# A change to a kernel

A Trainium2 kernel in raw Bass for eight cores. Each change is traced through the code before it is run; then its result is given, and at the end why.

## The inputs

From the reference program:

~~~python
D_MODEL = 1024
BATCH = 2
SEQ = 8192
DEPTH = 1
CHUNK = 64
N_LEFT_CHUNKS = 8
BAND = (N_LEFT_CHUNKS + 1) * CHUNK
MIX_WIDTH = D_MODEL
CONV_WIDTH = MIX_WIDTH // 2
ATTN_WIDTH = MIX_WIDTH - CONV_WIDTH
HEAD_DIM = 64
N_HEADS = ATTN_WIDTH // HEAD_DIM
CONV_KERNEL = 31
MAX_REL = 128
D_FF = 2816
FFN_CONV_KERNEL = 3
IN_COLS = 2 * CONV_WIDTH + 3 * ATTN_WIDTH
EPS = 1e-6
NEG_INF = -1e30
kernel_name = "chunk_causal_conformer_hybrid_block"
def setup_inputs(seed: int = 0) -> dict:
    key = jax.random.key(seed)
    ks = jax.random.split(key, 20)
    L = DEPTH
    nrm = jax.random.normal
    f32 = jnp.float32
    return {
        "x": nrm(ks[0], (BATCH, SEQ, D_MODEL), f32),
        "norm_mix_pre": 1.0 + 0.05 * nrm(ks[1], (L, D_MODEL), f32),
        "w_in": nrm(ks[2], (L, D_MODEL, IN_COLS), f32) * D_MODEL ** -0.5,
        "conv_dw_w": nrm(ks[3], (L, CONV_KERNEL, CONV_WIDTH), f32) * CONV_KERNEL ** -0.5,
        "conv_dw_b": 0.01 * nrm(ks[4], (L, CONV_WIDTH), f32),
        "conv_ln_g": 1.0 + 0.05 * nrm(ks[5], (L, CONV_WIDTH), f32),
        "conv_ln_b": 0.01 * nrm(ks[6], (L, CONV_WIDTH), f32),
        "rel_bias": 0.5 * nrm(ks[7], (L, N_HEADS, 2 * MAX_REL + 1), f32),
        "w_out": nrm(ks[8], (L, MIX_WIDTH, D_MODEL), f32) * MIX_WIDTH ** -0.5,
        "norm_mix_post": 1.0 + 0.05 * nrm(ks[9], (L, D_MODEL), f32),
        "norm_ffn_pre": 1.0 + 0.05 * nrm(ks[10], (L, D_MODEL), f32),
        "w_up": nrm(ks[11], (L, D_MODEL, 2 * D_FF), f32) * D_MODEL ** -0.5,
        "ffn_dw_w": nrm(ks[12], (L, FFN_CONV_KERNEL, 2 * D_FF), f32) * FFN_CONV_KERNEL ** -0.5,
        "ffn_dw_b": 0.01 * nrm(ks[13], (L, 2 * D_FF), f32),
        "w_down": nrm(ks[14], (L, D_FF, D_MODEL), f32) * D_FF ** -0.5,
        "norm_ffn_post": 1.0 + 0.05 * nrm(ks[15], (L, D_MODEL), f32),
    }
~~~

## The kernel

This version passes the check below. Parts that the changes do not touch are left out, as marked.

~~~python
import itertools
import numpy as np
from contextlib import ExitStack
import concourse.bass as bass
import concourse.mybir as mybir
from concourse.bass_utils import run_bass_kernel_spmd
F32 = mybir.dt.float32
BF16 = mybir.dt.bfloat16
AF = mybir.ActivationFunctionType
ALU = mybir.AluOpType
D = 1024
NT = 21
# ... lines 13 to 18 left out
NO = 257
QL = 32
class Waiter:
# ... lines 22 to 24 left out
    def wait_ge(self, sem, n):
        if n > 0 and self.passed.get(sem.name, 0) < n:
            self.eng.wait_ge(sem, n)
            self.passed[sem.name] = n
def plan_projections():
    jobs, count, flip = [], {"act": 0, "dve": 0}, 0
    for g, kinds in ((0, "kkkkvvvv"), (1, "kkkkqqqqv"), (2, "kkkkqqqqvvvv")):
        seen = {"k": 0, "q": 0, "v": 0}
        for kind in kinds:
            copies = []
            for _ in range(2 if (g, kind) == (0, "k") else 1):
# ... lines 36 to 38 left out
                copies.append((eng, count[eng]))
            jobs.append((g, kind, seen[kind], copies))
            seen[kind] += 1
    return jobs, count, flip
# ... lines 43 to 49 stand in the diff
VALUES = ((0, 1), (2, 3), (4,), (5, 6, 7), (8, 9))
DVE_JOBS = (18, 20, 23, 25, 28, 30)
CENTERED = {0: [0], 1: [1], 4: [2], 6: [3], 9: [4], 11: [5], 14: [6], 16: [7]}
# ... lines 53 to 57 left out
def plan_attention(count):
# ... lines 59 to 64 left out
    for P in range(-1, NP):
        if P + 1 < len(jobs):
            n += 1
            c = job[P] = Copy(4 + n % 2, "dve" if P in DVE_JOBS else "act", jobs[P + 1])
            count[c.eng] += 1
            c.n = count[c.eng]
    return job
ORDER = [5, 6, 7, 8, 9, 10, 11, 12, 4] + list(range(13, 21)) + [0, 1, 2, 3]
GROUP0 = {0: 0, 1: 4, 2: 5, 3: 9, 4: 13, 5: 17}
def plan_glu():
    out = []
    def block(g, c, h, between=()):
        out.extend([("gate", (g, c, h)), ("sig", (g, c, h))])
        out.extend(between)
        out.extend([("val", (g, c, h)), ("mul", (g, c, h))])
    T, Q, C = (lambda i: ("tile", i)), (lambda i: ("norm", i)), (lambda i: ("cast", i))
    out += [Q(0), Q(1), Q(2), T(0), C(0), Q(3), T(1)]
    block(2, 0, 0, [T(2), C(1), T(3), C(2)])
    out.append(C(3))
    block(2, 0, 1, [C(4), C(5)])
    block(2, 1, None, [Q(4)])
    block(2, 2, None, [Q(5), C(6)])
    out += [T(4), C(7)]
    block(2, 3, None, [T(5)])
    out += [Q(6), ("consts", 0)]
    block(3, 0, 0, [Q(7)])
    block(3, 1, 0, [Q(8), T(6)])
    block(3, 2, 0, [Q(9), T(7)])
    block(3, 3, 0, [Q(10)])
    block(3, 0, 1, [Q(11), T(8)])
    block(3, 1, 1, [Q(12), T(9)])
    block(3, 2, 1, [Q(13), T(10), ("taps", 0)])
    block(3, 3, 1, [T(11), ("wqkv", 0)])
    out += [Q(14), T(12)]
    for c in range(4):
        block(4, c, None, [Q(15 + c), ("wqkv", 1 + c), T(13 + c)])
        block(1, c, None)
    for c in range(4):
        block(5, c, None, [Q(19 + c)] * (c < 2) + [("wqkv", 5 + c)] * (c < 3) + [T(17 + c)])
        out.append(("store", c))
    return out
GLU = plan_glu()
BLOCK = {}
MIX = {}
for _kind, _what in GLU:
    if _kind in ("gate", "val"):
        BLOCK[_kind, _what] = len(BLOCK) + 1
    elif _kind == "mul":
        MIX[_what] = len(MIX) + 1
N_BLOCK, N_MIX = len(BLOCK), len(MIX)
# ... lines 115 to 118 left out
E_AT = {3: 0, 5: 1, 7: 2, 11: 3, 13: 4, 15: 5, 17: 6, 19: 7}
# ... lines 120 to 123 left out
def build_program():
    nc = bass.Bass("TRN2", target_bir_lowering=False)
    dr = lambda name, shape, dt=F32, kind="ExternalInput": nc.dram_tensor(name, shape, dt, kind=kind).ap()
    xw = dr("xw", [NT * 128, D])
    flag_d = dr("flag", [128, 1])
    w_glu_d = dr("w_glu", [128, 8 * 1024])
    w_qkv_d = dr("w_qkv", [D, 1536])
    w_out_d = dr("w_out", [D, D])
    w_up_d = dr("w_up", [D, 2 * DFF])
    w_down_d = dr("w_down", [DFF, D])
    gvec_d = dr("gvec", [4, D])
    wsh_d = dr("wsh", [128, 1280])
    mexp_d = dr("mexp", [128, 128])
# ... lines 137 to 143 stand in the diff
    scr1 = nc.dram_tensor("scr1", [4, 128, 8, NH], BF16).ap()
    scr2 = nc.dram_tensor("scr2", [4, 8, 128, NO], F32).ap()
    with ExitStack() as es:
        big = es.enter_context(nc.sbuf_tensor("big", [128, NB], F32))
        PS = es.enter_context(nc.psum_tensor("ps", [128, 8, 512], F32))
        sem = lambda name: es.enter_context(nc.semaphore(name))
        sems = lambda name, n: [sem("%s%d" % (name, i)) for i in range(n)]
        def view(off, shape, dt):
            n = int(np.prod(shape))
            nb = n * (4 if dt == F32 else 2)
            assert off % 4 == 0 and nb % 4 == 0 and off + nb <= NB * 4, (off, nb)
            ap = big[:, off // 4:(off + nb) // 4]
            if dt != F32:
                ap = ap.bitcast(dt)
            if len(shape) == 2:
                ap = ap.rearrange("p (a b) -> p a b", a=shape[0])
            elif len(shape) == 3:
                ap = ap.rearrange("p (a b c) -> p a b c", a=shape[0], b=shape[1])
            return ap
        ident_f = view(0, [128], F32)
        ident_b = view(512, [128], BF16)
        smat = view(768, [128], BF16)
        gbA = view(1024, [1024], F32)
        gbB = view(5120, [1024], F32)
        cvt = view(9216, [40], F32)
        fdw = view(9600, [44, 4], F32)
# ... lines 170 to 172 left out
        stat = view(10344, [448], F32)
        cols = [0]
        def newstats(n):
            i = cols[0]
            cols[0] += n
            assert cols[0] <= 448
            return [stat[:, i + k:i + k + 1] for k in range(n)]
# ... lines 180 to 190 stand in the diff
        qh = view(63744, [4, 32], BF16)
        pT_ring = [view(o, [2, 512], BF16) for o in (64000, 66048, 68096, 200832, 203648)]
        attn_tok = view(70144, [4, 512], BF16)
        T = [view(64000 + i * 5120, [20, 16, 8], BF16) for i in range(4)]
# ... lines 195 to 201 left out
        zst = [view(108160 + i * 8320, [8 * NO], F32) for i in range(4)]
        mean, var = [view(142080 + i * 1152, [NO], F32) for i in range(2)]
# ... lines 204 to 210 stand in the diff
        W_qkv = view(151680, [8, 1536], BF16)
        wsh = view(200832, [160, 8], BF16)
        mexp = view(203392, [16, 8], BF16)
        htok = view(203648, [512], BF16)
        pT_h = [view(204672 + i * 640, [10 * QL], BF16) for i in range(2)]
# ... lines 216 to 244 left out
        slot_of = lambda w: 12 if w == 0 else (w - 1) % 12
        psb = lambda b: PS[:, b, :]
# ... lines 247 to 249 left out
        def tile_dst(i):
            w = ORDER[i]
            g = group_of(w)
            j = w - GROUP0[g]
# ... lines 254 to 260 stand in the diff
        d_h1r, d_out, d_outl = sems("d_h1r", 2), sems("d_out", 2), sems("d_outl", 2)
        gain_mm, tr1, glu_mm, qkv_mm = sem("gain_mm"), sem("tr1"), sem("glu_mm"), sem("qkv_mm")
        hsc_mm, hav_mm, htr = sem("hsc_mm"), sem("hav_mm"), sem("htr")
        conv_mm, sums_mm, sc_mm, av_mm, job_mm = sem("conv_mm"), sem("sums_mm"), sem("sc_mm"), sem("av_mm"), sem("job_mm")
        wo_mm, tr2, up_mm, dn_mm = sem("wo_mm"), sem("tr2"), sem("up_mm"), sem("dn_mm")
        warmed, sq1, cp1, sig, cpa, expE = sem("warmed"), sem("sq1"), sem("cp1"), sem("sig"), sem("cpa"), sem("expE")
# ... lines 267 to 273 stand in the diff
        nh1_set, mean1, rstd1, vones, vflag, halved, affine = sem("nh1_set"), sem("mean1"), sem("rstd1"), sem("vones"), sem("vflag"), sem("halved"), sem("affine")
        mean2, rstd2, mean3, rstd3, mean4, rstd4, edge_s = sem("mean2"), sem("rstd2"), sem("mean3"), sem("rstd3"), sem("mean4"), sem("rstd4"), sem("edge_s")
# ... lines 276 to 281 left out
        of_copy = {"act": cpa, "dve": cpd}
# ... lines 283 to 312 left out
        for block in BLOCK:
# ... lines 314 to 321 left out
        def b_copy(n, x):
            g, kind, j, _ = seq_b[n - 1]
            if (g, kind) == (0, "k"):
                return (kT[:, j, 0:384], psb(job_bank[n])[:, 128:512]) if x else (kT[:, j, 12 * 128:13 * 128], psb(job_bank[n])[:, 0:128])
            dst, src = copy_parts((g, kind, j))
            return dst, src(job_bank[n])
        def pe_program():
            pe, at = nc.tensor, Waiter(nc.tensor)
            free = {}
            ring = [0]
            def take_bank():
                b = ring[0] % 6
                ring[0] += 1
                if b in free:
                    at.wait_ge(*free[b])
                return b
            def tile_transposes(i):
# ... lines 339 to 342 left out
                for k in range(8):
                    ins = pe.transpose(out=pt[:, k * 128:(k + 1) * 128], in_=ub[:, k * 128:(k + 1) * 128], identity=ident_b)
                ins.then_inc(tr1, 1)
            at.wait_ge(ones_set, 1)
            at.wait_ge(d_g0, 16)
            for h in range(2):
                ins = pe.matmul(psb(4 + h), lhsT=ones, rhs=g_row[:, h * 512:(h + 1) * 512], start=True, stop=True)
            ins.then_inc(gain_mm, 1)
            free[4] = free[5] = (gain_cp, 1)
            tiles_of = {2: 4, 3: 8, 1: 9, 4: 13, 5: 17, 0: 21}
            for kind, what in GLU:
                if kind == "tile":
                    tile_transposes(what)
                elif kind in ("gate", "val"):
                    g, c, h = what
                    lo, N = tokens(g, h)
                    wc = 2 * c + (kind == "val")
                    at.wait_ge(cp1, tiles_of[g] - 2 * (h == 0))
                    at.wait_ge(wg_cast, wc + 1)
                    b = take_bank()
                    for k in range(8):
                        ins = pe.matmul(psb(b)[:, :N], lhsT=W_glu[:, wc, k, :], rhs=uT[g][:, k, lo:lo + N], start=(k == 0), stop=(k == 7))
                    ins.then_inc(glu_mm, 1)
                    free[b] = (sig, MIX[what]) if kind == "gate" else (glu, MIX[what])
            at.wait_ge(d_wqkv, 128)
            made = {}
            for n, (g, kind, j, cs) in enumerate(seq_b, 1):
                at.wait_ge(cp1, tiles_of[g])
                b = take_bank()
                for k in range(8):
                    if kind == "v":
                        ins = pe.matmul(psb(b), lhsT=uT[g][:, k, j * 128:(j + 1) * 128], rhs=W_qkv[:, k, 1024:1536], start=(k == 0), stop=(k == 7))
                    else:
                        lo, N = (96, QL) if (g, kind) == (1, "q") else (0, 128 if g == 1 else 512)
                        col = j * 128 + (512 if kind == "k" else 0)
                        ins = pe.matmul(psb(b)[:, :N], lhsT=W_qkv[:, k, col:col + 128], rhs=uT[g][:, k, lo:lo + N], start=(k == 0), stop=(k == 7))
                ins.then_inc(qkv_mm, 1)
                eng, m = cs[-1]
                free[b] = made[(g, kind, j)] = (of_copy[eng], m)
                if n in HALO_SCORE:
# ... lines 383 to 403 stand in the diff
                            ins = pe.matmul(psb(b)[0:QL, hh * 65:hh * 65 + 65], lhsT=px[:, (hh * 5 + x) * QL:(hh * 5 + x + 1) * QL],
                                            rhs=V1[:, slot_of(4 - x), 2 * hp + hh, :], start=(hh == 0 and x == 0), stop=(hh == 1 and x == 4), skip_group_check=True)
                    ins.then_inc(hav_mm, 1)
                    free[b] = (hnorm, hp + 1)
            at.wait_ge(hnorm, 4)
            b = take_bank()
            assert b == HALO_OUT_BANK
            for c in range(4):
                ins = pe.transpose(out=psb16(b)[:, c * QL:(c + 1) * QL], in_=htok[0:QL, c * 128:(c + 1) * 128], identity=ident_b[0:QL, 0:QL])
            ins.then_inc(htr, 1)
            free[b] = (hcopy, 1)
            def channel_sums(u):
# ... lines 416 to 418 left out
                for j in range(2):
                    blk = 2 * u + j
                    for bank, src in ((6, cb_ring[u % 3]), (7, csq_ring[u % 3])):
                        ins = pe.matmul(psb(bank)[:, :NO], lhsT=smat, rhs=src[:, j, :], start=(blk == 0), stop=(blk == 31))
                ins.then_inc(sums_mm, 1)
            at.wait_ge(d_taps, 48)
            for u in range(16):
# ... lines 426 to 429 left out
                for j in range(2):
# ... lines 431 to 433 left out
                    for m in range(5):
                        ins = pe.matmul(PS[:, b, (m // 4):NO], lhsT=T[u // 2 % 4][:, (2 * u + j) % 4 * 5 + m, :, :].rearrange("p c r -> p (c r)"),
# ... lines 436 to 449 left out
            def job_block(c):
                g, kind, j = c.job
                take_gen(c)
                for k in range(8):
# ... lines 454 to 458 left out
                    ins = pe.matmul(psb(c.bank), lhsT=lhs, rhs=rhs, start=(k == 0), stop=(k == 7))
                ins.then_inc(job_mm, 1)
# ... lines 461 to 466 left out
            def score(s):
                g, hp, pk = STEPS[s]
                if s < 2:
                    at.wait_ge(csq, 32)
                kv_ready(g, "k", hp)
# ... lines 472 to 489 stand in the diff
                    at.wait_ge(vones, 2)
                if s == 0:
                    at.wait_ge(var_s, 2)
                if pk == 0:
                    at.wait_ge(onorm, s // 5)
                at.wait_ge(pmul, s + 1)
# ... lines 496 to 502 stand in the diff
                            x += 1
                ins.then_inc(av_mm, 1)
# ... lines 505 to 517 left out
            at.wait_ge(hcopy, 1)
            def out_tile(i):
                at.wait_ge(gmul2, i - 2)
                if i == 1:
                    at.wait_ge(cpd, count["dve"])
# ... lines 523 to 527 left out
                for half in range(2):
                    for k in range(8):
# ... lines 530 to 533 left out
                        ins = pe.matmul(psb(pair(i) + half)[0:m, :], lhsT=src, rhs=W_out[:, k, half * 512:(half + 1) * 512], start=(k == 0), stop=(k == 7))
                ins.then_inc(wo_mm, 1)
            def ffn_transposes(i):
# ... lines 537 to 542 left out
                for k in range(8):
                    ins = pe.transpose(out=pt[:, k * 128:k * 128 + m], in_=ub[:, k * 128:(k + 1) * 128], identity=ident_b[0:m, 0:m])
# ... lines 545 to 549 left out
            def up_block(si):
# ... lines 551 to 563 left out
                for k, v in [(k, v) for v in range(nv) for k in range(8)] if si < 2 else [(k, v) for k in range(8) for v in range(nv)]:
# ... lines 565 to 567 left out
                    ins = pe.matmul(pu[:, v, 0:mw], lhsT=wr[:, k, :], rhs=u2T[:, k, c0:c0 + mw], start=(k == 0), stop=(k == 7))
                ins.then_inc(up_mm, 1)
            def down_tile(tile):
# ... lines 571 to 576 left out
                for half, f in [(half, f) for f in range(22) for half in range(2)] if i == 0 else [(half, f) for half in range(2) for f in range(22)]:
# ... lines 578 to 581 left out
                    ins = pe.matmul(psb(b + half), lhsT=act_T[:, f, i * 128:(i + 1) * 128], rhs=W_down[:, f, half * 512:(half + 1) * 512],
# ... lines 583 to 592 left out
        def act_program():
# ... lines 594 to 601 left out
            def sigmoid(what):
                g, c, h = what
                N, n = tokens(g, h)[1], MIX[what]
                at.wait_ge(glu_mm, BLOCK["gate", what])
                at.wait_ge(glu, n - 2)
                act.activation(out=sigr[n % 2][:, :N], in_=psb(block_bank["gate", what])[:, :N], func=AF.Sigmoid).then_inc(sig, 1)
            act.dma_start(out=g_row, in_=gvec_d[0:1, :]).then_inc(d_g0, 16)
            act.dma_start(out=ident_f, in_=ident_d).then_inc(d_id, 16)
            at.wait_ge(nh1_set, 1)
            act.activation(out=warm, in_=nh1, func=AF.Square).then_inc(warmed, 1)
            for kind, what in GLU:
                if kind == "norm":
                    square1(what)
                elif kind == "tile":
                    tile_copy(what)
                elif kind == "sig":
                    sigmoid(what)
                elif kind == "consts":
                    act.dma_start(out=flag, in_=flag_d).then_inc(d_const, 16)
                    act.dma_start(out=cvt, in_=cvt_d).then_inc(d_const, 16)
                    act.dma_start(out=fdw, in_=fdw_d.rearrange("p (a b) -> p a b", a=44)).then_inc(d_const, 16)
            at.wait_ge(u1, NT)
            at.wait_ge(glu, N_MIX)
            for n, (g, kind, j, cs) in enumerate(seq_b, 1):
                for x, (eng, m) in enumerate(cs):
                    if eng != "act":
# ... lines 628 to 630 left out
                        at.wait_ge(of_copy[cs[0][0]], cs[0][1])
                    dst, src = b_copy(n, x)
# ... lines 633 to 644 stand in the diff
                        at.wait_ge(hsc_mm, 2 * hp + hh + 1)
# ... lines 646 to 652 stand in the diff
                    at.wait_ge(sums_mm, u - 2)
                    act.activation(out=csq_ring[u % 3][:, j, :], in_=PS[:, 2 * (u % 3) + j, 0:NO], func=AF.Square,
                                   bias=cvt[:, 2 * u + j:2 * u + j + 1]).then_inc(csq, 1)
            at.wait_ge(sums_mm, 16)
            act.mul(out=mean, in_=psb(6)[:, :NO], mul=1.0 / 512).then_inc(lnst, 1)
# ... lines 658 to 660 left out
            act.activation(out=var, in_=var, func=AF.Exp, scale=-0.5).then_inc(lnst, 1)
# ... lines 662 to 667 left out
            def exp_step(s):
                at.wait_ge(sc_mm, s + 1)
                at.wait_ge(av_mm, s - 4)
                act.activation(out=pT_ring[s % 5], in_=PS[:, 2 * (s % 2):2 * (s % 2) + 2, :], func=AF.Exp, scale=0.125).then_inc(pexp, 1)
# ... lines 672 to 735 left out
            for si, (H, j, iv) in enumerate(SEQ):
# ... lines 737 to 754 left out
                act.activation(out=ta[:, m0:1026].rearrange("p (v m) -> p v m", v=nv), in_=pu, func=AF.Identity, scale=fdw[:, cbk, 2:3],
                               bias=fdw[:, cbk, 3:4]).then_inc(ta_s, 1)
# ... lines 757 to 770 left out
        def dve_program():
# ... lines 772 to 790 left out
            for kind, what in GLU:
                if kind == "norm":
                    normalise1(what)
                elif kind == "cast":
# ... lines 795 to 798 left out
            def build_T(k):
# ... lines 800 to 804 left out
                dve.tensor_tensor(out=T[k % 4], in0=wsh[:, k * 20:(k + 1) * 20, :].unsqueeze(2).to_broadcast([128, 20, 16, 8]),
                                  in1=mexp.unsqueeze(1).to_broadcast([128, 20, 16, 8]), op=ALU.mult).then_inc(T_set, 1)
            at.wait_ge(u1, NT)
            at.wait_ge(glu, N_MIX)
            for n, (g, kind, j, cs) in enumerate(seq_b, 1):
                for x, (eng, m) in enumerate(cs):
# ... lines 811 to 814 left out
                        at.wait_ge(of_copy[cs[0][0]], cs[0][1])
                    dst, src = b_copy(n, x)
# ... lines 817 to 832 stand in the diff
                    at.wait_ge(hav_mm, hp + 1)
                    at.wait_ge(hnorm, hp)
                    dve.reciprocal(out=rdh[0:QL, :].unsqueeze(2), in_=ov[:, :, 64:65]).then_inc(hrec, 1)
                    at.wait_ge(hrec, hp + 1)
                    dve.tensor_tensor(out=htok[0:QL, 2 * hp * 64:(2 * hp + 2) * 64].rearrange("p (h d) -> p h d", h=2), in0=ov[:, :, 0:64],
# ... lines 838 to 844 stand in the diff
                b, c2 = 2 * (u % 3), cf[u // 4][:, 2 * u % 8:2 * u % 8 + 2, :]
                at.wait_ge(conv_mm, u + 1)
                dve.tensor_tensor(out=c2, in0=PS[:, b:b + 2, 0:NO], in1=cvt[:, 2 * u:2 * u + 2].unsqueeze(2).to_broadcast([128, 2, NO]), op=ALU.add).then_inc(cadd, 1)
# ... lines 848 to 853 left out
            dve.tensor_tensor(out=var, in0=mean, in1=mean, op=ALU.mult).then_inc(var_s, 1)
            at.wait_ge(var_s, 1)
            dve.scalar_tensor_tensor(out=var, in0=psb(7)[:, :NO], scalar=1.0 / 512, in1=var, op0=ALU.mult, op1=ALU.subtract).then_inc(var_s, 1)
# ... lines 857 to 861 left out
            def scale(q):
# ... lines 863 to 865 left out
                dve.tensor_tensor(out=z, in0=z, in1=var.unsqueeze(1).to_broadcast([128, 4, NO]), op=ALU.mult).then_inc(scaled, 1)
            def swish(i):
# ... lines 868 to 872 left out
                dve.scalar_tensor_tensor(out=cv, in0=th[:, 1:NO, :], scalar=1.0, in1=y[:, 1:NO, :], op0=ALU.add, op1=ALU.mult).then_inc(reord, 1)
                if q:
                    dve.scalar_tensor_tensor(out=conv_h[:, cc, :].unsqueeze(1), in0=th[:, 0:1, 2:4], scalar=1.0, in1=y[:, 0:1, 2:4], op0=ALU.add,
                                             op1=ALU.mult).then_inc(reord, 1)
            def copy_out(c):
# ... lines 878 to 881 left out
                dve.tensor_copy(out=dst, in_=src(c.bank)).then_inc(cpd, 1)
            def out_norm(s):
                g, hp, pk = STEPS[s]
                ov = PS[:, 6:8, 0:260].rearrange("p h (n d) -> p h n d", n=4)
                rd = rden.rearrange("p (h n) -> p h n", h=2).unsqueeze(3)
                n = 4 * (g - 2) + hp
# ... lines 888 to 890 left out
                at.wait_ge(orec, n + 1)
                at.wait_ge(d_at[hp], 64 * (g - 2))
# ... lines 893 to 899 stand in the diff
                if P in SWISH:
                    swish(SWISH[P])
                for q in CENTERED.get(P, ()):
                    center(q)
                for q in SCALED.get(P, ()):
                    scale(q)
# ... lines 906 to 914 stand in the diff
            def gain_mul(i):
                m = rows(i)
# ... lines 917 to 922 left out
                dve.tensor_tensor(out=two(h1r4[i % 4][0:m, :]), in0=PS[0:m, pair(i):pair(i) + 2, :], in1=two(gbB[0:m, :]), op=ALU.mult).then_inc(gmul2, 1)
            def add_x(i):
# ... lines 925 to 929 left out
                dve.scalar_tensor_tensor(out=h1, in0=h1, scalar=rs2[i][0:m, :], in1=xt4[i % 5][0:m, :], op0=ALU.mult, op1=ALU.add).then_inc(h1_s, 1)
            def normalise2(i):
# ... lines 932 to 934 left out
                dve.scalar_tensor_tensor(out=ub4[i % 3][0:m, :], in0=h1r4[i % 4][0:m, :], scalar=rs3[i][0:m, :], in1=gbA[0:m, :],
                                         op0=ALU.mult, op1=ALU.mult).then_inc(u2_s, 1)
# ... lines 937 to 982 left out
            oo, hr, hs = ot[1], h1f[1], [slice(0, 512), slice(512, 1024)]
            at.wait_ge(d_out[1], 16 * 7)
            at.wait_ge(oadd, 14)
            for h in range(2):
                at.wait_ge(sq4, 16 + h)
                dve.tensor_tensor(out=oo[:, hs[h]], in0=psb(down_bank(15) + h), in1=gbB[:, hs[h]], op=ALU.mult).then_inc(omul, 1)
            at.wait_ge(mean4, 16)
            dve.tensor_scalar(out=ms4[16], in0=ss4[16], scalar1=1.0 / D, scalar2=ms4[15], op0=ALU.mult, op1=ALU.add).then_inc(omul, 1)
# ... lines 991 to 993 left out
            for h in range(2):
                dve.scalar_tensor_tensor(out=oo[:, hs[h]], in0=oo[:, hs[h]], scalar=rs4[15], in1=hr[:, hs[h]], op0=ALU.mult, op1=ALU.add).then_inc(oadd, 1)
        def pool_program():
            pool, at = nc.gpsimd, Waiter(nc.gpsimd)
            def rstd(ss, ms, rs, squares, means, done, i, m=128):
                at.wait_ge(squares, i + 1)
                pool.tensor_scalar(out=ms[i][0:m, :], in0=ss[i][0:m, :], scalar1=1.0 / D, scalar2=EPS, op0=ALU.mult, op1=ALU.add).then_inc(means, 1)
                at.wait_ge(nh1_set, 1)
                at.wait_ge(means, i + 1)
                pool.tensor_tensor(out=rs[i][0:m, :], in0=ms[i][0:m, :], in1=nh1[0:m, :], op=ALU.pow).then_inc(done, 1)
            pool.memset(nh1, -0.5).then_inc(nh1_set, 1)
            for kind, what in GLU:
                if kind == "norm":
                    rstd(ss1, ms1, rs1, sq1, mean1, rstd1, what)
                elif kind == "wqkv":
                    pool.dma_start(out=W_qkv[:, what, :], in_=w_qkv_v[:, what, :]).then_inc(d_wqkv, 16)
                elif kind == "taps":
                    pool.dma_start(out=wsh, in_=wsh_d.rearrange("p (a b) -> p a b", b=8)).then_inc(d_taps, 16)
                    pool.dma_start(out=mexp, in_=mexp_d.rearrange("p (a b) -> p a b", b=8)).then_inc(d_taps, 16)
                    pool.dma_start(out=smat, in_=smat_d).then_inc(d_taps, 16)
            at.wait_ge(u1, NT)
# ... lines 1015 to 1029 stand in the diff
            at.wait_ge(halved, 1)
            for cc in range(4):
                at.wait_ge(d_zld[cc], 16)
                pool.tensor_scalar(out=zst[cc], in0=zst[cc], scalar1=half_ln[:, cc:cc + 1], scalar2=half_ln[:, 4 + cc:5 + cc], op0=ALU.mult, op1=ALU.add).then_inc(affine, 1)
# ... lines 1034 to 1076 left out
            pool.tensor_scalar(out=ms4[15], in0=ss4[15], scalar1=1.0 / D, scalar2=EPS, op0=ALU.mult, op1=ALU.add).then_inc(mean4, 1)
            at.wait_ge(omul, 18)
            pool.tensor_tensor(out=rs4[15], in0=ms4[16], in1=nh1, op=ALU.pow).then_inc(rstd4, 1)
        def sp_program():
            sp, at = nc.sync, Waiter(nc.sync)
            def load_x(i):
                w = ORDER[i]
                at.wait_ge(u1, i - 7)
                sp.dma_start(out=xring[i % 8], in_=xw[w * 128:(w + 1) * 128, :]).then_inc(d_x[i % 8], 16)
            def load_wg(i):
                sp.dma_start(out=wst[i], in_=w_glu_d[:, i * 1024:(i + 1) * 1024]).then_inc(d_wg[i], 16)
# ... lines 1088 to 1093 left out
            load_wg(6)
            load_wg(7)
            for i in range(6, NT):
                load_x(i)
            for c in range(4):
                at.wait_ge(glu, MIX[5, c, None])
                sp.dma_start(out=scr1[c], in_=hglu[:, c, :, :]).then_inc(d_hst[c], 16)
# ... lines 1101 to 1108 stand in the diff
                g, c = 2 + q // 4, q % 4
                at.wait_ge(onorm, q + 1)
                for n in range(4):
                    sp.dma_start_transpose(out=attn_outT[:, c, 512 * (g - 2) + 128 * n:512 * (g - 2) + 128 * (n + 1)],
                                           in_=attn_tok[:, n, c * 128:(c + 1) * 128]).then_inc(d_at[c], 16)
            for P in range(NP):
# ... lines 1115 to 1118 left out
                if P in Z_STORE:
                    cc = Z_STORE[P]
                    at.wait_ge(scaled, 2 * cc + 2)
                    sp.dma_start(out=scr2[cc].rearrange("b q n -> q b n"), in_=cf[cc]).then_inc(d_zst[cc], 16)
                if P in Z_LOAD:
                    cc = Z_LOAD[P]
                    at.wait_ge(d_zst[cc], 16)
                    sp.dma_start(out=zst[cc].rearrange("p (r n) -> p r n", r=8), in_=scr2[cc].rearrange("b (c r) n -> (b c) r n", r=8)).then_inc(d_zld[cc], 16)
            def load_x2(i):
# ... lines 1128 to 1130 left out
                sp.dma_start(out=xt4[i % 5][0:m, :], in_=src).then_inc(d_xu[i % 5], 16)
# ... lines 1132 to 1145 left out
            for tile in range(16):
                at.wait_ge(oadd, tile - 1)
                at.wait_ge(d_h1w[(tile + 1) % 4], h1w_count(tile + 1))
                sp.dma_start(out=h1f[tile % 2], in_=h1s[tile * 128:(tile + 1) * 128, :]).then_inc(d_h1r[tile % 2], 16)
                if tile < 15:
                    at.wait_ge(oadd, tile + 1)
                    sp.dma_start(out=out_d[tile * 128:(tile + 1) * 128, :], in_=ot[tile % 2]).then_inc(d_out[tile % 2], 16)
            at.wait_ge(oadd, 16)
            sp.dma_start(out=out_d[15 * 128:16 * 128, 0:512], in_=ot[1][:, 0:512]).then_inc(d_outl[0], 16)
# ... lines 1155 to 1164 left out
_CACHE = {}
def _prep_shared(inp):
# ... lines 1167 to 1176 stand in the diff
    ok = (d >= 0) & (d <= 30)
    ch = cc * 128 + b * 16 + c16
    wsh = np.ascontiguousarray(np.where(ok, w[np.clip(30 - d, 0, 30), ch], f32(0.0)), dtype=f32).reshape(128, 1280)
    w_in = np.asarray(inp["w_in"], f32)[0]
    w_glu = np.ascontiguousarray(w_in[:, 0:1024].reshape(8, 128, 2, 4, 128)[:, :, ::-1].transpose(1, 3, 2, 0, 4)).reshape(128, 8192)
    q = np.arange(128)
    mexp = (q[:, None] // 8 == q[None, :] // 8).astype(f32)
    smat = (q[:, None] % 8 == q[None, :] % 8).astype(f32)
    cw = np.repeat(np.asarray(inp["conv_dw_b"], f32)[0].reshape(32, 16).T[:, None], 8, axis=1).reshape(128, 32)
    cvt = np.ascontiguousarray(np.concatenate([cw] + [np.asarray(inp[k], f32)[0].reshape(4, 128).T for k in ("conv_ln_g", "conv_ln_b")], axis=1))
    fd = np.concatenate([np.asarray(inp["ffn_dw_w"], f32)[0], np.asarray(inp["ffn_dw_b"], f32)], axis=0)
    fdw = np.ascontiguousarray(fd.reshape(4, 44, 128).transpose(2, 1, 0)).reshape(128, 176)
    gvec = np.ascontiguousarray(np.concatenate([np.asarray(inp[k], f32) for k in
                                                ("norm_mix_pre", "norm_mix_post", "norm_ffn_pre", "norm_ffn_post")], axis=0))
    return {
        "w_glu": w_glu, "w_qkv": np.ascontiguousarray(w_in[:, 1024:]),
# ... lines 1193 to 1199 stand in the diff
    x = np.asarray(inputs["x"], np.float32)
    shared = _prep_shared(inputs)
    in_maps = []
    for c in range(8):
        b, s = c // 4, (c % 4) * OWN
        xwin = np.zeros((NT * 128, D), np.float32)
# ... lines 1206 to 1210 left out
        m["flag"] = np.full((128, 1), 1.0 if s > 0 else 0.0, np.float32)
        in_maps.append(m)
# ... lines 1213 to 1215 left out
    res = run_bass_kernel_spmd(nc, in_maps, core_ids=list(range(8)))
    kernel.last_results = res
    out = np.empty((2, 8192, D), np.float32)
# ... lines 1219 to 1222 left out
~~~

## The check

Each version is built for the chip and then run in the instruction-level simulator with its race detector on. The run must end, and the outputs must be finite and agree with the reference within bounds. A version can fail by a data race, a semaphore race, a deadlock, NaN or inf, wrong values, a read of memory that it has not written, or a refusal by the build. The simulator fills memory that was never written with NaN and refuses most reads of bytes that still belong to an earlier tile. The race detector takes semaphore waits and drains, with what follows from them, as order. Queue order serves between TensorE's matmuls and transposes, except in the row-tile case below; on another engine it does not order a compute instruction's write after an earlier compute instruction's read, whatever the distance. It also counts as data races, when nothing orders them, two engines on one PSUM bank and 32-partition quadrant, reads included; two matmuls from different row tiles of one tiling mode into one bank and quadrant; and two Pool instructions in which different Q7 cores both read or both write the same 16 partitions, the cores being counted from each operand's start partition. A wait on an engine's compute instruction covers its earlier compute instructions. Most reads of SBUF or PSUM bytes last written under another tensor's name are refused, padding included.

## Change 1, to the kernel above

~~~diff
--- before.py
+++ after.py
@@ -43,7 +43,8 @@
 STEPS = [(g, hp, pk) for g in range(2, 6) for hp in range(4) for pk in range(5)]
 NS = len(STEPS)
 NP = NS // 2
-PACKS = [(4, [(0, 0, 1), (5, 1, 3)]), (3, [(1, 0, 2), (6, 2, 2)]), (2, [(2, 0, 3), (7, 3, 1)]), (1, [(3, 0, 4)]), (0, [(4, 0, 4)])]
+PACKS = [[(0, 0, 1), (5, 1, 3)], [(1, 0, 2), (6, 2, 2)], [(2, 0, 3), (7, 3, 1)], [(3, 0, 4)], [(4, 0, 4)]]
+NEAR = [(slice(0, 3), 0, 3), (slice(1, 4), 0, 3), (slice(2, 4), 0, 2), (slice(0, 4, 3), 2, 2), (slice(0, 2), 1, 2)]
 class Copy:
     def __init__(self, bank, eng, job):
         self.bank, self.eng, self.job, self.n = bank, eng, job, None
@@ -137,7 +138,8 @@
     smat_d = dr("smat", [128, 128])
     cvt_d = dr("cvt", [128, 40])
     fdw_d = dr("fdw", [128, 44 * 4])
-    biasT_d = dr("biasT", [8, 128, 640])
+    biasT_d = dr("biasT", [128, 8, 256])
+    cfar_d = dr("cfar", [128, 8])
     ident_d = dr("ident", [128, 128])
     out_d = dr("out", [OWN, D], F32, "ExternalOutput")
     h1s = nc.dram_tensor("h1s", [OWN, D], F32).ap()
@@ -180,11 +182,15 @@
         warm = newstats(1)[0]
         half_ln = stat[:, cols[0]:cols[0] + 8]
         cols[0] += 8
+        cfar = stat[:, cols[0]:cols[0] + 8]
+        cols[0] += 8
+        nfar = stat[:, cols[0]:cols[0] + 8]
+        cols[0] += 8
         ss1, ms1, rs1 = newstats(NT), newstats(NT), newstats(NT)
         ss2, ms2, rs2 = newstats(NQ), newstats(NQ), newstats(NQ)
         ss3, ms3, rs3 = newstats(NQ), newstats(NQ), newstats(NQ)
         ss4, ms4, rs4 = newstats(17), newstats(17), newstats(16)
-        E = view(12288, [8, 1024], BF16)
+        E = view(12288, [8, 4, 128], BF16)
         kT = view(28672, [4, 13 * 128], BF16)
         V1 = view(41984, [13, 8, 65], BF16)
         qT = [view(55552 + i * 4096, [4, 512], BF16) for i in range(2)]
@@ -204,7 +210,7 @@
         cb_ring = [view(144384 + i * 1152, [2, NO], BF16) for i in range(3)]
         csq_ring = [view(147840 + i * 1152, [2, NO], BF16) for i in range(3)]
         tanh_b = [view(o, [4, NO], F32) for o in (146304, 142080)]
-        etmp = [view(o, [640], F32) for o in (101120, 103680, 60032)]
+        near = [view(101120, [5, 256], F32), view(60032, [3, 256], F32)]
         uT = {2: view(124800, [8, 512], BF16), 1: view(132992, [8, 128], BF16), 0: view(135040, [8, 512], BF16)}
         for i in range(3):
             uT[3 + i] = view(176256 + i * 8192, [8, 512], BF16)
@@ -254,7 +260,7 @@
             return uT[g][:, :, j * 128:(j + 1) * 128]
         d_g0, d_id, d_const, d_taps, d_gain2, d_gain3 = sem("d_g0"), sem("d_id"), sem("d_const"), sem("d_taps"), sem("d_gain2"), sem("d_gain3")
         d_x, d_wg, d_wqkv = sems("d_x", 8), sems("d_wg", 8), sem("d_wqkv")
-        d_hst, d_hld, d_bias, d_biasp = sems("d_hst", 4), sems("d_hld", 4), sems("d_bias", 3), sems("d_biasp", 3)
+        d_hst, d_hld, d_bias = sems("d_hst", 4), sems("d_hld", 4), sems("d_bias", 2)
         d_zst, d_zld, d_wout = sems("d_zst", 4), sems("d_zld", 4), sem("d_wout")
         d_xu, d_h1w, d_wup, d_wdown = sems("d_xu", 5), sems("d_h1w", 4), sems("d_wup", NRING), sem("d_wdown")
         d_at = sems("d_at", 4)
@@ -267,7 +273,7 @@
         hexp, csq, lnst, pexp, tanh_s = sem("hexp"), sem("csq"), sem("lnst"), sem("pexp"), sem("tanh_s")
         sq2, sq3, cp2, xs_cp, ta_s, gelu_s, sq4 = sem("sq2"), sem("sq3"), sem("cp2"), sem("xs_cp"), sem("ta_s"), sem("gelu_s"), sem("sq4")
         ones_set, gain_cp, idb, u1, wg_cast, glu = sem("ones_set"), sem("gain_cp"), sem("idb"), sem("u1"), sem("wg_cast"), sem("glu")
-        cpd, T_set, E_cp, hmul, hrec, hnorm, hcopy = sem("cpd"), sem("T_set"), sem("E_cp"), sem("hmul"), sem("hrec"), sem("hnorm"), sem("hcopy")
+        cpd, T_set, far_neg, E_mask, hmul, hrec, hnorm, hcopy = sem("cpd"), sem("T_set"), sem("far_neg"), sem("E_mask"), sem("hmul"), sem("hrec"), sem("hnorm"), sem("hcopy")
         cadd, cbf, var_s, centered, scaled, reord = sem("cadd"), sem("cbf"), sem("var_s"), sem("centered"), sem("scaled"), sem("reord")
         pmul, orec, onorm = sem("pmul"), sem("orec"), sem("onorm")
         gmul2, h1_s, u2_s, tap1, tap0, ffmul, omul, oadd = sem("gmul2"), sem("h1_s"), sem("u2_s"), sem("tap1"), sem("tap0"), sem("ffmul"), sem("omul"), sem("oadd")
@@ -383,21 +389,24 @@
                     hp = HALO_SCORE[n]
                     for key in ((0, "k", hp), (1, "k", hp), (1, "q", hp)):
                         at.wait_ge(*made[key])
+                    hb = [take_bank(), take_bank()]
+                    for x in range(5):
+                        kk = slot_of(4 - x) * 128
+                        for hh in range(2):
+                            p0 = hh * 64
+                            ins = pe.matmul(psb(hb[hh])[:, x * QL:(x + 1) * QL], lhsT=kT[p0:p0 + 64, hp, kk:kk + 128], rhs=qh[p0:p0 + 64, hp, :],
+                                            start=(x == 0), stop=(x == 4), skip_group_check=True)
+                            if x == 4:
+                                ins.then_inc(hsc_mm, 1)
                     for hh in range(2):
-                        b, p0 = take_bank(), hh * 64
-                        for x in range(5):
-                            kk = slot_of(4 - x) * 128
-                            ins = pe.matmul(psb(b)[:, x * QL:(x + 1) * QL], lhsT=kT[p0:p0 + 64, hp, kk:kk + 128], rhs=qh[p0:p0 + 64, hp, :],
-                                            start=(x == 0), stop=(x == 4), skip_group_check=True)
-                        ins.then_inc(hsc_mm, 1)
-                        free[b] = (hexp, 2 * hp + hh + 1)
+                        free[hb[hh]] = (hexp, 2 * hp + hh + 1)
                 if n in HALO_AV:
                     hp = HALO_AV[n]
                     for x in range(4):
                         at.wait_ge(*made[(0, "v", x)])
                     at.wait_ge(*made[(1, "v", 0)])
                     at.wait_ge(vflag, 2)
-                    at.wait_ge(hmul, hp + 1)
+                    at.wait_ge(hmul, 2 * hp + 2)
                     b, px = take_bank(), pT_h[hp % 2]
                     for hh in range(2):
                         for x in range(5):
@@ -472,18 +481,19 @@
                 kv_ready(g, "q", hp)
                 at.wait_ge(pexp, s - 1)
                 pp = PS[:, 2 * (s % 2):2 * (s % 2) + 2, :]
-                e0, segs = PACKS[pk]
-                for hh in range(2):
-                    p0, o = hh * 64, 0
-                    for x, (j, i0, ni) in enumerate(segs):
-                        kk = slot_of(GROUP0[g] - 4 + j) * 128
+                segs = PACKS[pk]
+                o = 0
+                for x, (j, i0, ni) in enumerate(segs):
+                    kk = slot_of(GROUP0[g] - 4 + j) * 128
+                    for hh in range(2):
+                        p0 = hh * 64
                         ins = pe.matmul(pp[:, hh, o:o + ni * 128], lhsT=kT[p0:p0 + 64, hp, kk:kk + 128], rhs=qT[g % 2][p0:p0 + 64, hp, i0 * 128:(i0 + ni) * 128],
                                         start=(x == 0), stop=(x == len(segs) - 1), skip_group_check=True)
-                        o += ni * 128
+                    o += ni * 128
                 ins.then_inc(sc_mm, 1)
             def values(s):
                 g, hp, pk = STEPS[s]
-                for j, i0, ni in PACKS[pk][1]:
+                for j, i0, ni in PACKS[pk]:
                     if j >= 4:
                         kv_ready(g, "v", j - 4)
                 if g >= 4:
@@ -496,7 +506,7 @@
                 pT = pT_ring[s % 5]
                 for hh in range(2):
                     x = 0
-                    for (j, i0, ni) in PACKS[pk][1]:
+                    for (j, i0, ni) in PACKS[pk]:
                         for i in range(i0, i0 + ni):
                             ins = pe.matmul(psb(6 + hh)[:, i * 65:i * 65 + 65], lhsT=pT[:, hh, x * 128:(x + 1) * 128],
                                             rhs=V1[:, slot_of(GROUP0[g] - 4 + j), 2 * hp + hh, :], start=(pk == 0 and x == 0), stop=(pk == 4 and x == 3), skip_group_check=True)
@@ -633,12 +643,11 @@
                     act.copy(out=dst, in_=src).then_inc(cpa, 1)
                 if n in E_AT:
                     h = E_AT[n]
-                    if h < 3:
-                        at.wait_ge(d_bias[h], 16)
-                    else:
-                        at.wait_ge(d_biasp[h % 3], 16 * (h // 3))
+                    at.wait_ge(d_bias[h // 5], 16)
+                    at.wait_ge(far_neg, 1)
                     at.wait_ge(glu_mm, N_BLOCK)
-                    act.activation(out=E[:, h, 0:640], in_=etmp[h % 3], func=AF.Exp).then_inc(expE, 1)
+                    act.activation(out=E[:, h, 1:3, :], in_=near[h // 5][:, h % 5, :].rearrange("p (j x) -> p j x", j=2), func=AF.Exp,
+                                   bias=nfar[:, h:h + 1]).then_inc(expE, 1)
                 if n in HALO_SCORE:
                     hp = HALO_SCORE[n]
                     for hh in range(2):
@@ -646,7 +655,7 @@
                         at.wait_ge(hav_mm, hp - 1)
                         act.activation(out=pT_h[hp % 2][:, hh * 5 * QL:(hh + 1) * 5 * QL], in_=psb(halo_bank[hp][hh])[:, 0:5 * QL], func=AF.Exp,
                                        scale=0.125).then_inc(hexp, 1)
-            at.wait_ge(d_const, 48)
+            at.wait_ge(d_const, 64)
             for u in range(16):
                 for j in range(2):
                     at.wait_ge(cadd, u + 1)
@@ -817,16 +826,15 @@
                     dve.tensor_copy(out=dst, in_=src).then_inc(cpd, 1)
                 if n % 2 == 0 and n <= 8:
                     build_T(n // 2 - 1)
-                if n - 1 in E_AT:
-                    h = E_AT[n - 1]
-                    at.wait_ge(expE, h + 1)
-                    dve.tensor_copy(out=E[:, h, 640:1024], in_=E[:, h, 0:384]).then_inc(E_cp, 1)
                 if n in HALO_SCORE:
                     hp = HALO_SCORE[n]
                     px4 = pT_h[hp % 2].rearrange("p (h j x) -> p h j x", h=2, x=QL)
-                    ev = E[:, 2 * hp:2 * hp + 2, 0:640].rearrange("p h (j x) -> p h j x", x=128)[:, :, :, 128 - QL:128]
+                    ev = E[:, 2 * hp:2 * hp + 2, :, 128 - QL:128]
                     at.wait_ge(hexp, 2 * hp + 2)
-                    dve.tensor_tensor(out=px4, in0=px4, in1=ev, op=ALU.mult).then_inc(hmul, 1)
+                    at.wait_ge(E_mask, 2)
+                    dve.tensor_tensor(out=px4[:, :, 4, :], in0=px4[:, :, 4, :], in1=ev[:, :, 0, :], op=ALU.mult).then_inc(hmul, 1)
+                    at.wait_ge(expE, 2 * hp + 2)
+                    dve.tensor_tensor(out=px4[:, :, 0:2, :], in0=px4[:, :, 0:2, :], in1=ev[:, :, 1:3, :], op=ALU.mult).then_inc(hmul, 1)
                 if n in HALO_AV:
                     hp = HALO_AV[n]
                     ov = psb(hav_bank[hp])[0:QL, 0:130].rearrange("p (h d) -> p h d", h=2)
@@ -838,7 +846,7 @@
                                       in1=rdh[0:QL, :].unsqueeze(2).to_broadcast([QL, 2, 64]), op=ALU.mult).then_inc(hnorm, 1)
             at.wait_ge(htr, 1)
             dve.tensor_copy(out=attn_h, in_=psb16(HALO_OUT_BANK)[:, 0:4 * QL].rearrange("p (c t) -> p c t", c=4)).then_inc(hcopy, 1)
-            at.wait_ge(d_const, 48)
+            at.wait_ge(d_const, 64)
             for c in range(4):
                 at.wait_ge(d_hst[c], 16)
             for u in range(16):
@@ -893,7 +901,7 @@
                 dve.tensor_tensor(out=attn_tok[:, :, 2 * hp * 64:(2 * hp + 2) * 64].rearrange("p n (h d) -> p h n d", h=2), in0=ov[:, :, :, 0:64],
                                   in1=rd.to_broadcast([128, 2, 4, 64]), op=ALU.mult).then_inc(onorm, 1)
             at.wait_ge(cadd, 16)
-            at.wait_ge(E_cp, 8)
+            at.wait_ge(expE, 8)
             for P in range(-1, NP):
                 if P >= 1 and P % 5 in (0, 3):
                     out_norm(2 * P - 1 if P % 5 == 0 else 2 * P - 2)
@@ -906,9 +914,11 @@
                 for s in (2 * P + 2, 2 * P + 3):
                     if s < NS:
                         g, hp, pk = STEPS[s]
-                        e0 = PACKS[pk][0]
                         at.wait_ge(pexp, s + 1)
-                        dve.tensor_tensor(out=pT_ring[s % 5], in0=pT_ring[s % 5], in1=E[:, 2 * hp:2 * hp + 2, e0 * 128:(e0 + 4) * 128], op=ALU.mult).then_inc(pmul, 1)
+                        pb = pT_ring[s % 5].rearrange("p h (i x) -> p h i x", i=4)
+                        blocks_of, e0, ne = NEAR[pk]
+                        pb = pb[:, :, blocks_of, :]
+                        dve.tensor_tensor(out=pb, in0=pb, in1=E[:, 2 * hp:2 * hp + 2, e0:e0 + ne, :], op=ALU.mult).then_inc(pmul, 1)
                 if P in jobs and jobs[P].eng == "dve":
                     copy_out(jobs[P])
             out_norm(NS - 1)
@@ -1015,15 +1025,16 @@
             at.wait_ge(tr1, NT)
             at.wait_ge(glu, N_MIX)
             pool.memset(V1[:, :, :, 64:65], 1.0).then_inc(vones, 1)
-            at.wait_ge(d_const, 48)
+            at.wait_ge(d_const, 64)
             at.wait_ge(vones, 1)
             for a, b in ((0, 4), (12, 13)):
                 pool.tensor_scalar(out=V1[:, a:b, :, 64:65], in0=V1[:, a:b, :, 64:65], scalar1=flag, scalar2=1e-30,
                                    op0=ALU.mult, op1=ALU.max).then_inc(vflag, 1)
+            at.wait_ge(glu_mm, N_BLOCK)
+            pool.memset(E[:, :, 0:4:3, :], 1.0).then_inc(E_mask, 1)
+            at.wait_ge(E_mask, 1)
+            pool.memset(E[0:64, :, 0:4:3, 64:128], 0.0).then_inc(E_mask, 1)
             pool.tensor_scalar(out=half_ln, in0=cvt[:, 32:40], scalar1=0.5, scalar2=None, op0=ALU.mult).then_inc(halved, 1)
-            for h in range(3, 8):
-                at.wait_ge(expE, h - 2)
-                pool.dma_start(out=etmp[h % 3], in_=biasT_d[h]).then_inc(d_biasp[h % 3], 16)
             at.wait_ge(av_mm, 20)
             at.wait_ge(vflag, 2)
             pool.memset(V1[:, 0:4, :, 64:65], 1.0).then_inc(vones, 1)
@@ -1101,8 +1112,8 @@
                 if c == 0:
                     at.wait_ge(wg_cast, 8)
                     at.wait_ge(gain_mm, 1)
-                    for h in range(3):
-                        sp.dma_start(out=etmp[h], in_=biasT_d[h]).then_inc(d_bias[h], 16)
+                    sp.dma_start(out=near[0], in_=biasT_d[:, 0:5, :]).then_inc(d_bias[0], 16)
+                    sp.dma_start(out=near[1], in_=biasT_d[:, 5:8, :]).then_inc(d_bias[1], 16)
                 at.wait_ge(d_hst[c], 16)
                 sp.dma_start(out=hin[:, c, :, :], in_=scr1[c].rearrange("(b c) s n -> (c s) b n", c=16)).then_inc(d_hld[c], 16)
             def transpose_out(q):
@@ -1167,10 +1178,11 @@
     f32 = np.float32
     rel = np.asarray(inp["rel_bias"], f32)[0]
     ki = np.arange(128)[:, None]
-    qi = np.arange(640)[None, :]
+    qi = np.arange(256)[None, :]
     idx = np.clip(qi - ki, -128, 128) + 128
     dc = qi // 64 - ki // 64
-    biasT = np.ascontiguousarray(np.where((dc >= 0) & (dc <= 8), rel[:, idx], f32(-30000.0)), dtype=f32)
+    biasT = np.ascontiguousarray(np.where(dc >= 0, rel[:, idx], f32(-30000.0)).transpose(1, 0, 2), dtype=f32)
+    cfar = np.ascontiguousarray(np.broadcast_to(rel[:, 256], (128, 8)), dtype=f32)
     w = np.asarray(inp["conv_dw_w"], f32)[0]
     c16, s, cc, b, m, r = np.ogrid[0:16, 0:8, 0:4, 0:8, 0:5, 0:8]
     d = 8 * m + r - s
@@ -1193,7 +1205,7 @@
         "w_out": np.ascontiguousarray(np.asarray(inp["w_out"], f32)[0]),
         "w_up": np.ascontiguousarray(np.asarray(inp["w_up"], f32)[0]),
         "w_down": np.ascontiguousarray(np.asarray(inp["w_down"], f32)[0]),
-        "gvec": gvec, "wsh": wsh, "mexp": mexp, "smat": smat, "cvt": cvt, "fdw": fdw, "biasT": biasT,
+        "gvec": gvec, "wsh": wsh, "mexp": mexp, "smat": smat, "cvt": cvt, "fdw": fdw, "biasT": biasT, "cfar": cfar,
         "ident": np.eye(128, dtype=f32),
     }
 def kernel(**inputs):
~~~

### Trace

1. Hunks in diff order.
- `PACKS` loses its first elements; `NEAR` (block slice, E start, E count) is new.
- `biasT_d` becomes [128, 8, 256]; `cfar_d` [128, 8] is new.
- `stat` gets 8 columns `cfar` and 8 `nfar`; `E` shrinks to [8, 4, 128].
- `near` (two views) replaces three `etmp`.
- `d_bias` goes from three to two semaphores and `d_biasp` goes.
- `far_neg` and `E_mask` replace `E_cp`.
- PE halo scores take two banks and interleave `hh`; the AV wait becomes `hmul` at 2hp+2.
- PE `score` interleaves `hh`; `values` iterates the new `PACKS`.
- ACT: E exp reads `near`, with bias `nfar`, after `far_neg`; the `d_const` wait becomes 64.
- DVE: the E copy is removed, the halo multiply is split, `d_const` is 64, `expE` 8 replaces `E_cp` 8, and the main multiply uses `NEAR`.
- Pool: `d_const` 64, two E memsets, bias loads removed.
- SP: two `near` loads.
- Host: narrower `biasT`, new `cfar`.

2. Does `NEAR` match the packs? The block distance is i + 4 - j.
- pk 0: (0,0,1) gives 4; (5,1,3) gives 0, 1, 2. Blocks 0:3 take E 0, 1, 2.
- pk 1: distances 3, 4, 0, 1. Blocks 1:4 take E 0, 1, 2.
- pk 2: 2, 3, 4, 0. Blocks 2:4 take E 0, 1.
- pk 3: 1, 2, 3, 4. Blocks 0 and 3 take E 2, 3.
- pk 4: 0, 1, 2, 3. Blocks 0:2 take E 1, 2.

So E 0 and E 3 must be the distance-4 mask, E 1 distance 0, and E 2 distance 1. At distance 4 the chunk difference is 9 only for key half 0 with query half 1. `E[0:64, :, 0:4:3, 64:128]` set to 0.0 after the 1.0 fill is exactly that. Scaling each head by exp(-rel[:, 256]) cancels in the normalisation. Arithmetic agrees.

3. Do the halo multiplies use the same convention? Score column x uses key `slot_of(4 - x)`, hence distance x. `px4[:, :, 4, :]` takes E 0 and `px4[:, :, 0:2, :]` takes E 1:3; x = 2, 3 stay at 1. Two increments per hp make `hmul` 2hp+2, which is 2 for hp 0 and 8 for hp 3. That matches the PE wait.

4. Does interleaving `hh` put two row tiles into one bank? The halo rows p0 = 0 and 64 go to `psb(hb[0])` and `psb(hb[1])`, consecutive ring numbers modulo 6, so different banks. In `score`, `pp[:, hh, ...]` gives banks 0 and 1 for s = 0, and 2 and 3 for s = 1. The PSUM page's row-tile collision needs one bank, so it does not arise. Each bank's group still starts at x = 0 in that bank, so `first_mm` clears only its own bank. The last instruction carries `sc_mm`, and a wait on it covers the earlier ones.

5. Space: `E` takes 8 × 4 × 128 × 2 = 8192 bytes, 12288 to 20480, half of before. `near[0]` takes 5120 bytes, 101120 to 106240, the span of the two old buffers. `near[1]` takes 3072 bytes, 60032 to 63104, against the old end of 62592. It stays inside `qT[1]` (59648 to 63744). What else held the extra 512 bytes earlier lies in unprinted lines; this stays open.

6. Who loads `near`, and does ACT wait rightly? SP issues both loads, one semaphore each, 16 each. ACT waits `d_bias[h // 5]`: h = 0 to 4 on index 0, h = 5 to 7 on index 1. Each semaphore has one DMA. That part is sound.

7. Who writes `nfar`, and who raises `far_neg`? ACT executes `at.wait_ge(far_neg, 1)` before the first exp, at n = 3 (E_AT[3] = 0). `far_neg` occurs in the diff only in its declaration and in this wait. `nfar` occurs only in its view and as `bias=nfar[:, h:h + 1]`. Neither name is in the previous version, so left-out unchanged lines cannot raise one or write the other. Could a hunk be missing? The hunk headers carry a running offset: the PE hunk at old 496 goes to 506 and the ACT hunk at old 633 goes to 643, both +10, so nothing was inserted between them. On DVE, old 646 goes to 655 and old 817 to 826, both +9. The Pool hunk shows no negation either; `half_ln` is the only `tensor_scalar` there beside `vflag`. So no increment exists.

8. Does `d_const` reach 64? The increments are in ACT's `consts` branch: `flag`, `cvt`, `fdw`, 16 each. `("consts", 0)` occurs once in `plan_glu`. That makes 48. `cfar_d` is declared and filled on the host, but no printed DMA reads it and none could sit in an unchanged line, since the name is new. The same offsets show that block untouched. Pool's `at.wait_ge(d_const, 64)`, ACT's before `for u in range(16)` and DVE's after `hcopy` are therefore all above the total of 48.

9. What follows at run time? After the GLU phase, Pool sets `vones` to 1 and stops on `d_const` 64. `vflag`, both `E_mask` increments and `halved` never come. ACT passes the copies for n = 1 to 3 and stops at `far_neg`. `expE` stays 0, and the later `cpa` and `hexp` increments stay missing. DVE can go no further than the halo multiply, where `hexp` is short. PE runs out of freed banks or meets a missing `made` count. No engine left running can release another.

10. Could another failure come sooner? The unwritten `nfar` holds NaN, but the exp behind the `far_neg` wait never issues, so no such read takes place. The E memsets come after Pool's stop. A shape refusal looks unlikely: `E[:, h, 1:3, :]` and the rearranged `near` are both [128, 2, 128], and `NEAR` slices have matching counts on both sides. The 512 bytes of step 5 remain the only open item before the stop.

11. Weighing: the missing increment of `far_neg` and the shortfall of `d_const` (48 against 64) each stop the kernel on every schedule. A race on the added `near[1]` bytes is only possible and not shown by printed lines. The forecast is that the kernel would hang, ACT at `far_neg` and Pool at `d_const`.

Verdict before the run: it deadlocks (chance of passing: 2 in 100).

### Result

The version deadlocked.

~~~text
DeadlockException: Deadlock detected!
simulate(): machine quiescent with 5 timeline(s) still parked — deadlock:
  Core 0: ACT is stuck at I-6072 (EventSemaphore, just before kernel.py:649): far_neg (Sem212) is 0 and must be >= 1. Nothing found on this core adds to it.
  Core 0: PL is stuck at I-8887 (EventSemaphore, just before kernel.py:1031): d_const (Sem102) is 48 and must be >= 64. Everything found on this core that adds to it has run; ACT I-5927 (DMACopy, kernel.py:632) is the last in program order.
  Core 0: PE is stuck at I-786 (EventSemaphore, just before kernel.py:384): cpa (Sem190) is 3 and must be >= 4. ACT I-6077 (TensorCopy, kernel.py:643) would add 1, but comes 5 instructions after I-6072, where ACT is stuck; 42 more instructions would add to it.
  Core 0: SP is stuck at I-9592 (EventSemaphore, just before kernel.py:1133): scaled (Sem222) is 0 and must be >= 2. DVE I-7614 (TensorTensor, kernel.py:874) would add 1, but comes 166 instructions after I-7448, where DVE is stuck; 7 more instructions would add to it.
  Core 0: DVE is stuck at I-7448 (EventSemaphore, just before kernel.py:826): qkv_mm (Sem173) is 9 and must be >= 11. PE I-794 (Matmult, kernel.py:384) would add 1, but comes 8 instructions after I-786, where PE is stuck; 19 more instructions would add to it.
~~~

## Trying a fix

Steps 7 and 8 found this. ACT is parked on `far_neg` at 0 against 1, with nothing adding to it, and Pool on `d_const` at 48 against 64. The change omits the load of `cfar` and its negation into `nfar`; PE, SP and DVE wait behind those two.

~~~diff
--- before.py
+++ after.py
@@ -629,4 +629,5 @@
                 elif kind == "consts":
                     act.dma_start(out=flag, in_=flag_d).then_inc(d_const, 16)
+                    act.dma_start(out=cfar, in_=cfar_d).then_inc(d_const, 16)
                     act.dma_start(out=cvt, in_=cvt_d).then_inc(d_const, 16)
                     act.dma_start(out=fdw, in_=fdw_d.rearrange("p (a b) -> p a b", a=44)).then_inc(d_const, 16)
@@ -1027,4 +1028,5 @@
             pool.memset(V1[:, :, :, 64:65], 1.0).then_inc(vones, 1)
             at.wait_ge(d_const, 64)
+            pool.tensor_scalar(out=nfar, in0=cfar, scalar1=-1.0, scalar2=None, op0=ALU.mult).then_inc(far_neg, 1)
             at.wait_ge(vones, 1)
             for a, b in ((0, 4), (12, 13)):
~~~

Four loads of 16 bring `d_const` to 64, the full total, so every printed wait counts them all. Pool then writes `nfar` and raises `far_neg`, waiting on nothing that follows ACT's stop. The `stat` columns already exist, so no space is added. The risks are the extra 512 bytes of `near[1]`, left open in step 5, and the new E and halo orders. A pass is more likely. Chance of passing: 84 in 100.

The patched version passed the check.

The pass confirms that the load and the negation close both waits, and that the larger `near[1]` and the new `E` and halo orders hold in the check; the patched version was not run on a chip. The patch cures the fault and keeps the whole change. It adds no wait, and no overlap is given up. Neither addition was tested alone.

## Why change 1 failed

The deciding rule, that a wait above the sum of all possible increments never ends, follows from the code and the message. Before the change the three loads of the `consts` branch met waits for 48, and there was no `far_neg`.

The hang guide in the Trainium skill lists unsatisfiable semaphore waits as a cause of hangs, so a chip would hang too (not run).

The trace in hindsight. Steps 7 and 8 decided it, and both hold on the missing increments.

One label in step 7 is false: "On DVE, old 646 goes to 655". That hunk is ACT code; its +9 is right, as is 817 to 826.

Step 9's halo multiply was only a bound: DVE stopped earlier, for want of a projection block, while halo scores need group-1 queries, jobs 13 to 16 in the order of `plan_projections`. For PE it named two possibilities. With `qkv_mm` at 9 PE stood before the tenth block's matmuls, where a `cpa` wait is one for a freed bank.

Step 5 left 512 bytes of `near[1]` open because of unprinted lines. The patched version keeps that view and passed, so the check found no fault there.

To carry over. When a change adds a semaphore or raises a wait's target, list every increment of that semaphore and add them up; a declared buffer with no writer beside it points to a missing instruction.
